# A change to a kernel

A Trainium2 kernel in raw Bass. Each change is traced through the code before it is run; then its result is given, and at the end why.

## The inputs

From the reference program:

~~~python
D_MODEL = 1024
BATCH = 1
SEQ = 1024
DEPTH = 1
DEC_BATCH = 8
DEC_SEQ = 1
PAST_LEN = 8192
PAGE_SIZE = 128
N_META = 16
RMS_EPS = 1e-6
MLA_HEADS = 16
Q_LORA = 384
KV_LORA = 256
NOPE_DIM = 64
ROPE_DIM = 32
V_DIM = D_MODEL // MLA_HEADS
ROPE_THETA = 10000.0
Q_BLOCK = 128
MLA_SCALE = (NOPE_DIM + ROPE_DIM) ** -0.5
NEG_BIG = -1e30
GDN_HEADS = 8
GDN_DK = 128
GDN_DV = D_MODEL // GDN_HEADS
GDN_KEY = GDN_HEADS * GDN_DK
GDN_VAL = GDN_HEADS * GDN_DV
GDN_QKV = 2 * GDN_KEY + GDN_VAL
CONV_W = 4
CHUNK = 64
N_GROUPS = 4
EXPERTS_PER_GROUP = 8
N_EXPERTS = N_GROUPS * EXPERTS_PER_GROUP
TOP_K = 2
D_EXPERT = 256
MOE_BLOCK = 128
OFF_KV = Q_LORA
OFF_QKV = OFF_KV + KV_LORA + ROPE_DIM
OFF_Z = OFF_QKV + GDN_QKV
OFF_B = OFF_Z + GDN_VAL
OFF_A = OFF_B + GDN_HEADS
OFF_GM = OFF_A + GDN_HEADS
OFF_GG = OFF_GM + D_MODEL
D_IN = OFF_GG + D_MODEL
IN_SPLITS = [OFF_KV, OFF_QKV, OFF_Z, OFF_B, OFF_A, OFF_GM, OFF_GG]
kernel_name = 'hybrid_mla_gdn_hmoe_step'
~~~

The reference program's inputs, by name, type and shape:

~~~text
x_prompt: float32 [1, 1024, 1024]
x_sample: float32 [8, 1, 1024]
cache_kv_latent: float32 [1, 640, 128, 256]
cache_k_rope: float32 [1, 640, 128, 32]
page_table: int32 [8, 64]
state_conv: float32 [1, 8, 3, 3072]
state_gdn: float32 [1, 8, 8, 128, 128]
meta_tokens: float32 [16, 1024]
norm_mix: float32 [1, 1024]
w_in: float32 [1, 1024, 6832]
q_norm: float32 [1, 384]
w_uq: float32 [1, 384, 16, 96]
kv_norm: float32 [1, 256]
w_uk: float32 [1, 256, 16, 64]
w_uv: float32 [1, 256, 16, 64]
conv_w: float32 [1, 4, 3072]
a_log: float32 [1, 8]
dt_bias: float32 [1, 8]
gdn_norm: float32 [1, 128]
w_out: float32 [1, 1024, 1024]
norm_ffn: float32 [1, 1024]
w_group: float32 [1, 1024, 4]
b_group: float32 [1, 4]
w_router: float32 [1, 1024, 32]
b_router: float32 [1, 32]
w_gate: float32 [1, 32, 1024, 256]
w_up: float32 [1, 32, 1024, 256]
w_down: float32 [1, 32, 256, 1024]
norm_final: float32 [1024]
~~~

## The kernel

This version passes the check below. Parts that the changes do not touch are left out, as marked.

~~~python
from contextlib import ExitStack
import concourse.bass as bass
from concourse import mybir
F32 = mybir.dt.float32
I32 = mybir.dt.int32
F32R = mybir.dt.float32r
BF16 = mybir.dt.bfloat16
ALU = mybir.AluOpType
ACT = mybir.ActivationFunctionType
AX_X = mybir.AxisListType.X
P = 128
D = 1024
KD = D // P
NS = 8
META = 16
SEQ = 1024
PROMPT = META + SEQ
ROWS = NS + PROMPT
HEAD_ROWS = NS + META
NT = 1 + SEQ // P
TILES = [(0, HEAD_ROWS)] + [(HEAD_ROWS + P * i, P) for i in range(NT - 1)]
CHUNKS = [(NS, META)] + TILES[1:]
EPS = 1e-6
HEADS = 16
QL = 384
KQ = QL // P
CL = 256
NOPE = 64
ROPE = 32
HALF = ROPE // 2
QK = NOPE + ROPE
# ... lines 32 to 44 left out
EXPERTS = GROUPS * PER_GROUP
DE = 256
BLOCKS = (2 * ROWS + EXPERTS * (P - 1) + P - 1) // P
SLOTS = BLOCKS * P
BANK = 512
# ... lines 50 to 64 left out
    def sb(self, name, shape, dt=F32):
        return self.stack.enter_context(self.nc.sbuf_tensor(name, shape, dt))
    def ps(self, name, shape):
        return self.stack.enter_context(self.nc.psum_tensor(name, shape, F32))
    def sem(self, name):
        self.sems.append(self.nc.alloc_semaphore(name=name))
        return self.sems[-1]
# ... lines 72 to 77 left out
def chained(eng, sem):
    count = [0]
    def link(ins):
        count[0] += 1
        ins.then_inc(sem, 1)
        eng.wait_ge(sem, count[0])
# ... lines 84 to 88 left out
        last = nc.tensor.matmul(out, lhs[a], rhs[b], start=(start and i == 0), stop=(stop and i == 2))
    return last
def load_constants(k):
# ... lines 92 to 98 left out
    with k.scope() as s:
        rows = s.sb("vec_rows", [P, P])
# ... lines 101 to 103 left out
        with nc.Block() as block:
            @block.sync
            def _(sp):
# ... lines 107 to 109 left out
                sp.dma_start(rows[V_CONV:V_MIX, :], d["conv_w"].rearrange("a w (j p) -> (a w j) p", p=P)).then_inc(c_loaded, 16)
                sp.dma_start(rows[V_MIX:V_Q, :], d["norm_mix"].rearrange("a (j p) -> (a j) p", p=P)).then_inc(c_loaded, 16)
                sp.dma_start(rows[V_Q:V_GDN, :], d["q_norm"].rearrange("a (j p) -> (a j) p", p=P)).then_inc(c_loaded, 16)
                sp.dma_start(rows[V_GDN:V_GDN + 1, :], d["gdn_norm"]).then_inc(c_loaded, 16)
            @block.vector
            def _(dve):
# ... lines 116 to 118 left out
                nc.vector.memset(rows[:], 0.0).then_inc(c_zero, 1)
# ... lines 120 to 122 left out
            def _(pe):
                pe.wait_ge(c_loaded, 6 * 16)
                nc.tensor.transpose(turned[:], rows[:], k.ident[:]).then_inc(c_turned, 1)
def normalise_input(k):
    nc, d = k.nc, k.dram
    with k.scope() as s:
# ... lines 129 to 135 left out
        zeroed, masked, hi_kept, lo_made = (s.sem(f"na_{n}") for n in ("zeroed", "masked", "hi_kept", "lo_made"))
        squared, meaned, inverted, rooted, scaled, turn_done, kept = (s.sem(f"na_{n}") for n in (
            "squared", "meaned", "inverted", "rooted", "scaled", "turned", "kept"))
        with nc.Block() as block:
            @block.sync
            def _(sp):
                for t, (r0, n) in enumerate(TILES):
# ... lines 143 to 145 left out
                    if t == 0:
                        sp.dma_start(x[0:NS, 0, :], d["x_sample"].rearrange("b t d -> (b t) d")).then_inc(loaded[0], 16)
                        sp.dma_start(x[NS:HEAD_ROWS, 0, :], d["meta_tokens"]).then_inc(loaded[0], 16)
# ... lines 149 to 151 left out
            def _(pool):
                nc.gpsimd.memset(k.qd[:, 0, :], 0.0)
                nc.gpsimd.memset(k.kvd[:, 0, :], 0.0).then_inc(zeroed, 1)
            @block.scalar
            def _(act):
# ... lines 157 to 160 left out
                def keep_hi(t):
                    r0, n = TILES[t]
                    act.wait_ge(masked, t + 1)
                    nc.scalar.copy(k.hT_hi[:, :, r0:r0 + n], m[:, :, 0:n]).then_inc(hi_kept, 1)
# ... lines 165 to 175 left out
            def _(dve):
# ... lines 177 to 189 left out
                for t, (r0, n) in enumerate(TILES):
                    dve.wait_ge(squared, t + 1)
                    nc.vector.tensor_scalar(mean[0:n, t:t + 1], ss[0:n, t:t + 1], 1.0 / D, EPS,
                                            ALU.mult, ALU.add).then_inc(meaned, 1)
# ... lines 194 to 213 left out
def project_input(k):
    nc, d = k.nc, k.dram
    w_in = d["w_in"][0].rearrange("(c p) n -> p c n", p=P)
    projT = d["projT"].rearrange("(g c) p t -> g p c t", c=4)
    with k.scope() as s:
# ... lines 219 to 229 stand in the diff
                (OFF_BA, 2 * GH, [(r0, n, t) for t, (r0, n) in enumerate(CHUNKS)] + [(0, NS, NT)],
                 lambda n, t: k.ba[0:n, t, :])]
        token_units = sum(len(j[2]) for j in jobs)
        assert token_units % 2 == 0
        J = len(jobs)
        runs = [(OFF_QKV, 0, 2, ACT.Copy), (OFF_QKV + 2 * BANK, 2, 4, ACT.Copy), (OFF_QKV + 6 * BANK, 6, 2, ACT.Silu), (OFF_G, 8, 4, ACT.Sigmoid)]
        with nc.Block() as block:
            @block.sync
            def _(sp):
                def load(before, c0, n, first):
                    for x in range(4):
                        if not first or x >= 2:
                            sp.wait_ge(w_split, before * 4 + (x - 1))
                        sp.dma_start(piece[:, x % 2, :, 0:n], w_in[:, 2 * x:2 * x + 2, bass.ds(c0, n)]).then_inc(piece_loaded[x % 2], 16)
                for i, (c0, n, tiles, _) in enumerate(jobs):
                    load(i, c0, n, i == 0)
                for c0, g0, ng, _ in runs:
                    with sp.Fori(0, ng // 2) as i:
# ... lines 248 to 250 left out
            def _(pe):
# ... lines 252 to 262 left out
                for _, g0, ng, _ in runs:
                    with pe.Fori(0, ng // 2) as i:
                        for h in range(2):
                            slot = (J + h) % 2
# ... lines 267 to 276 left out
            def _(dve):
                def split_weights(slot, n, before):
                    for x in range(4):
# ... lines 280 to 286 left out
                        nc.vector.tensor_tensor(w_lo[:, slot, 2 * x:2 * x + 2, 0:n], mine, m[:, :, 0:n], ALU.subtract).then_inc(w_split, 1)
# ... lines 288 to 291 left out
                for _, g0, ng, _ in runs:
                    with dve.Fori(0, ng // 2) as i:
                        for h in range(2):
                            dve.wait_ge(acc_ready, i * 8 + (token_units + 4 * (g0 + h - 1)))
                            split_weights((J + h) % 2, BANK, i * 2 + (J + g0 + h))
            @block.scalar
            def _(act):
                unit = 0
                for i, (c0, n, tiles, to) in enumerate(jobs):
                    for r0, m, t in tiles:
                        act.wait_ge(acc_ready, unit + 1)
                        nc.scalar.activation(to(m, t), acc[0:m, unit % 2, 0, 0:n], ACT.Copy).then_inc(acc_kept, 1)
                        unit += 1
                for _, g0, ng, func in runs:
                    with act.Fori(0, ng // 2) as i:
                        for h in range(2):
                            if g0:
                                act.wait_ge(stored[h], i * 16 + 16 * (g0 // 2))
                            for c4 in range(4):
                                u = 4 * (g0 + h) + c4
                                act.wait_ge(acc_ready, i * 8 + (token_units + u + 1))
                                for b, (a0, a1) in enumerate(SPANS):
                                    last = nc.scalar.activation(out[:, h, c4, a0:a1], acc[:, u % 2, b, 0:a1 - a0], func)
# ... lines 315 to 323 stand in the diff
                            pool.wait_ge(acc_kept, i * 8 + (token_units + 4 * (g0 + h) + 4))
                            pool.dma_start(projT[bass.ds(i * 2 + (g0 + h), 1)].rearrange("g p c t -> p (g c) t"),
                                           out[:, h]).then_inc(stored[h], 16)
# ... lines 327 to 332 stand in the diff
        state_rows = s.sb("cv_state_rows", [3 * NS, 3 * D])
        stateT = s.sb("cv_stateT", [P, GC, 3 * NS])
        x = s.sb("cv_x", [P, 4, ROWS])
        y = s.sb("cv_y", [P, 4, ROWS])
        tail = s.sb("cv_tail", [NS, 3 * D])
        tail_p = s.sb("cv_tail_p", [3, 3 * D])
        norm = s.sb("cv_norm", [P, 4, ROWS])
        tail_ps = s.ps("cv_tail_ps", [NS, 2, BANK])
        sum_ps = s.ps("cv_sum_ps", [P, 2, 3, BANK])
# ... lines 342 to 354 left out
        with nc.Block() as block:
# ... lines 356 to 369 left out
            def _(dve):
# ... lines 371 to 380 left out
                for j in range(GC):
# ... lines 382 to 386 left out
                    for i in range(3):
# ... lines 388 to 391 left out
                        nc.vector.scalar_tensor_tensor(out=yj[:, 0:NS], in0=earlier(j, 2 - i), scalar=w(j, 2 - i),
                                                       in1=yj[:, 0:NS], op0=ALU.mult, op1=ALU.add).then_inc(
# ... lines 394 to 421 left out
            def _(pe):
# ... lines 423 to 438 left out
                for j in range(GC):
# ... lines 440 to 443 left out
                    nc.tensor.transpose(tail_ps[0:3, j % 2, P:2 * P], x[:, j % 4, ROWS - 3:], k.ident[:]).then_inc(tail_turned, 1)
                    if j in BATCH:
                        sums(BATCH[j])
def gdn_gates(k):
    nc, d = k.nc, k.dram
    NB = NT + 1
    with k.scope() as s:
# ... lines 451 to 456 left out
        loaded, step, acted = s.sem("gg_loaded"), s.sem("gg_step"), s.sem("gg_acted")
        sums = s.sem("gg_sums")
        sums_kept, diffed = s.sem("gg_sums_kept"), s.sem("gg_diffed")
        with nc.Block() as block:
# ... lines 461 to 494 left out
            def _(pe):
# ... lines 496 to 499 left out
                nc.tensor.matmul(t_ps[:, 0, :], k.ones[0:META, :], k.g[0:META, 0, :], start=True, stop=True).then_inc(sums, 1)
def gdn_prompt(k):
    nc, d = k.nc, k.dram
    with k.scope() as s:
        levels = s.sb("gp_levels", [P, 7, P])
        S = s.sb("gp_state", [P, GH, DK])
# ... lines 506 to 509 left out
        consts, zeroed = s.sem("gp_consts"), s.sem("gp_zeroed")
# ... lines 511 to 527 left out
        with nc.Block() as block:
# ... lines 529 to 541 left out
            def _(pe):
# ... lines 543 to 547 left out
                for c in range(NT):
# ... lines 549 to 581 left out
                    for l in range(1, LV[c]):
# ... lines 583 to 598 left out
                        if l == 2:
# ... lines 600 to 602 left out
                            else:
                                pe.wait_ge(zeroed, 1)
# ... lines 605 to 625 left out
            def _(dve):
                nc.vector.memset(S[:], 0.0).then_inc(zeroed, 1)
                dve.wait_ge(consts, 16)
                for c in range(NT):
# ... lines 630 to 647 left out
                    nc.vector.tensor_tensor(ktok[0:n], ps[0][0:n], k.left[0:n, c, :].unsqueeze(2).to_broadcast([n, GH, P]), ALU.mult).then_inc(ktok_kept, 1)
# ... lines 649 to 655 left out
                    for l in range(1, LV[c]):
# ... lines 657 to 663 left out
                        if l == 2:
# ... lines 665 to 668 left out
                            nc.vector.tensor_tensor(r[0:n], r[0:n], k.beta[0:n, c, :].unsqueeze(2).to_broadcast([n, GH, P]), ALU.mult).then_inc(r_ready, 1)
# ... lines 670 to 672 left out
                    nc.vector.tensor_tensor(S[:], decayed[:], ps[2][:], ALU.add).then_inc(S_ready, 1)
            @block.gpsimd
            def _(pool):
                pool.wait_ge(consts, 16)
                pool.wait_ge(zeroed, 1)
                for c in range(NT):
                    sl, n = cols(c)
                    pool.wait_ge(local, 4 * c + 4)
                    for l in range(LV[c]):
# ... lines 682 to 686 left out
                        nc.gpsimd.tensor_tensor(B[0:n, :, 0:n], LT[0:n, :, 0:n],
                                                levels[0:n, l, 0:n].unsqueeze(1).to_broadcast([n, GH, n]), ALU.mult).then_inc(masked, 1)
                        if l == 1:
                            pool.wait_ge(exps, 2 * c + 1)
                            for i, to in ((GH, kg), (0, qg)):
                                nc.gpsimd.tensor_tensor(to[:, :, 0:n], k.convT[:, i:i + GH, sl], row_exp[:, :, 0:n], ALU.mult).then_inc(scaled_k, 1)
                        if l == 2:
                            if c:
                                pool.wait_ge(S_ready, c)
                            nc.gpsimd.tensor_tensor(decayed[:], S[:], k.total_exp[:, c, :].unsqueeze(2).to_broadcast([P, GH, DK]), ALU.mult).then_inc(S_decayed, 1)
# ... lines 697 to 718 left out
def gdn_sample(k):
# ... lines 720 to 722 left out
    with k.scope() as s:
        S = k.sample_state
# ... lines 725 to 734 left out
        rows = s.ps("gs_rows", [pairs, 2, P])
        upd = s.ps("gs_upd", [P, 2, 4, P])
        loaded, stored = s.sem("gs_loaded"), s.sem("gs_stored")
        pe_step, step, scaled, owned, updated, added = (s.sem(f"gs_{n}") for n in ("pe_step", "step", "scaled", "owned", "updated", "added"))
        with nc.Block() as block:
# ... lines 740 to 749 left out
            def _(pe):
# ... lines 751 to 753 left out
                nc.tensor.transpose(rows[:, 0, :], kq[:, 0], k.ident[:]).then_inc(pe_step, 1)
# ... lines 755 to 759 left out
                nc.tensor.transpose(rows[:, 1, :], delta[:], k.ident[:]).then_inc(pe_step, 1)
# ... lines 761 to 766 left out
            def _(pool):
                pool.wait_ge(step, 2)
                pool.wait_ge(pe_step, 2)
                for h in range(GH):
                    nc.gpsimd.tensor_tensor(S[:, :, h, :], S[:, :, h, :], gb[:, 0, h, :].unsqueeze(2).to_broadcast([P, NS, DK]), ALU.mult).then_inc(scaled, 1)
            @block.vector
            def _(dve):
# ... lines 774 to 792 left out
                V.tensor_tensor(oT[:], qs[:], t[:], ALU.add).then_inc(step, 1)
                dve.wait_ge(pe_step, 3)
                V.tensor_copy(drow[:], rows[:, 1, :]).then_inc(step, 1)
                dve.wait_ge(step, 7)
                def pick(g):
                    if g >= 2:
                        dve.wait_ge(updated, g - 1)
                    V.tensor_tensor(own[:, g % 2], drow[:].unsqueeze(1).to_broadcast([pairs, 4, P]),
                                    k.ident[0:pairs, 4 * g:4 * g + 4].unsqueeze(2).to_broadcast([pairs, 4, P]), ALU.mult).then_inc(owned, 1)
                pick(0)
                for g in range(N4):
# ... lines 804 to 809 left out
                    V.tensor_tensor(mine, mine, upd[:, g % 2], ALU.add).then_inc(added, 1)
# ... lines 811 to 816 left out
        squared, summed, logged, rooted, step, done = (s.sem(f"ge_{n}") for n in ("squared", "summed", "logged", "rooted", "step", "done"))
# ... lines 818 to 875 left out
def mla_latents(k):
    nc, d = k.nc, k.dram
    with k.scope() as s:
# ... lines 879 to 886 left out
        loaded, step, acted, turn_done, turn_kept = (s.sem(f"ml_{n}") for n in ("loaded", "step", "acted", "turned", "kept"))
        stored = s.sem("ml_stored")
        with nc.Block() as block:
            @block.sync
            def _(sp):
# ... lines 892 to 896 left out
                for c in range(KQ):
                    sp.dma_start(k.wuq[:, c, :, 0:QK], d["w_uq"][0, c * P:(c + 1) * P]).then_inc(k.w_loaded, 16)
                sp.dma_start(k.wuk[:], d["w_uk"][0].rearrange("(c p) h n -> p c (h n)", p=P)).then_inc(k.w_loaded, 16)
                sp.dma_start(k.turns_of[NOPE:P, :], d["c_ropeT"]).then_inc(k.w_loaded, 16)
                sp.wait_ge(step, 7)
                lat, ro = kvd[:, :, 0:CL], pad[:, :, NOPE:QK]
                for name, src, w in (("latent", lat, CL), ("rope", ro, ROPE)):
                    op, os = d[f"new_{name}_prompt"][0, 0], d[f"new_{name}_sample"][0, :, 0, :]
                    sp.dma_start(os, src[0:NS, 0, :]).then_inc(stored, 16)
                    sp.dma_start(op[0:META], src[NS:HEAD_ROWS, 0, :]).then_inc(stored, 16)
                    sp.dma_start(op[META:].rearrange("(t p) c -> p t c", p=P), src[:, 1:, :]).then_inc(stored, 16)
                sp.wait_ge(stored, 16 * 6)
            @block.vector
            def _(dve):
# ... lines 911 to 915 left out
                cos, sin = rope[:, :, 0:HALF], rope[:, :, HALF:ROPE]
# ... lines 917 to 932 left out
                for t, (r0, n) in enumerate(TILES):
# ... lines 934 to 937 left out
                    nc.vector.tensor_tensor(k.qlT[:, :, r0:r0 + n], bank[:, 1, 0:KQ * P].rearrange("p (c r) -> p c r", c=KQ)[:, :, 0:n],
                                            k.vecT[:, V_Q:V_GDN].unsqueeze(2).to_broadcast([P, KQ, n]), ALU.mult).then_inc(turn_kept, 1)
            @block.scalar
            def _(act):
                act.wait_ge(step, 1)
                act.wait_ge(loaded, 64)
                at = 0
                for t, (r0, n) in enumerate(TILES):
                    for i, (src, w) in enumerate(((kvd, CL), (qd, QL))):
                        if at:
                            act.wait_ge(acted, at)
# ... lines 949 to 953 left out
            def _(pe):
                pe.wait_ge(step, 7)
                for t, (r0, n) in enumerate(TILES):
# ... lines 957 to 961 left out
                    nc.tensor.transpose(bank[0:QK, 0, 2 * P:2 * P + n], pad[0:n, t, :], eye)
                    for c in range(KQ):
                        last = nc.tensor.transpose(bank[:, 1, c * P:c * P + n], qd[0:n, t, c * P:(c + 1) * P], eye)
                    last.then_inc(turn_done, 1)
def attend_prompt(k):
    nc, d = k.nc, k.dram
    PAIRS = HEADS // 2
    PER = 2 * NT
# ... lines 970 to 999 stand in the diff
            hp, i = divmod(u, PER)
            t, a = divmod(i, 2)
            n = CHUNKS[t][1]
            kl = META + P * t
            base = 0 if a == 0 else 3 * BANK - max(0, kl - 2 * BANK)
            return hp, t, a, n, kl, base
# ... lines 1006 to 1011 left out
        def keys(j):
            return (0, META) if j == 0 else (META + P * (j - 1), P)
        def pieces(a, b):
            while a < b:
                e = min(b, (a // BANK + 1) * BANK)
                yield a, e
                a = e
# ... lines 1019 to 1026 stand in the diff
                def load(hp):
                    sp.dma_start(gm[:, hp % 2, NS:], d["projT"][GM0 + hp, :, NS:]).then_inc(pair_loaded[hp % 2], 16)
                    sp.dma_start(mix[:, hp % 2, NS:], d["mixT"][hp, :, NS:]).then_inc(pair_loaded[hp % 2], 16)
                sp.dma_start(future32[:], d["c_future"]).then_inc(loaded, 16)
                load(0)
                load(1)
                for hp in range(PAIRS):
                    sp.wait_ge(mixed, NT * (hp + 1))
                    sp.dma_start(d["mixT"][hp, :, NS:], mix[:, hp % 2, NS:]).then_inc(pair_stored[hp % 2], 16)
                    if hp + 2 < PAIRS:
                        sp.wait_ge(pair_stored[hp % 2], 16 * (hp // 2 + 1))
                        load(hp + 2)
                for i in range(2):
                    sp.wait_ge(pair_stored[i], 16 * PAIRS // 2)
            @block.gpsimd
# ... lines 1042 to 1060 stand in the diff
                    mixes[0] += 1
                    pool.wait_ge(gated, w + 1)
                    pool.wait_ge(roped, turns[0])
                    mine = mix[:, hp % 2, r0:r0 + n]
                    nc.gpsimd.tensor_tensor(mine, mine, og[:, w % 2, 0:n], ALU.add).then_inc(mixed, 1)
                for i in range(4):
# ... lines 1067 to 1077 stand in the diff
                    if u >= 5 and u % 2 == 1:
                        mix_in((u - 5) // 2)
# ... lines 1080 to 1102 stand in the diff
                                nc.tensor.matmul(mid[:, a * HEAD_ROWS:(a + 1) * HEAD_ROWS], k.wuq[:, c, 2 * hp + a, :], k.qlT[:, c, 0:HEAD_ROWS],
                                                 start=(c == 0), stop=(c == KQ - 1))
                        for c in range(2):
                            last = nc.tensor.matmul(mid[:, 2 * HEAD_ROWS:2 * HEAD_ROWS + META], k.wuk[:, c, hp * P:(hp + 1) * P], k.latT[:, c, NS:HEAD_ROWS],
                                                    start=(c == 0), stop=(c == 1))
                    last.then_inc(mid_made, 1)
                def make_values(j):
# ... lines 1110 to 1113 left out
                    for b in range(2):
                        for c in range(2):
                            last = nc.tensor.matmul(sc[0:n, 3 * (j % 2) + b, :], k.latT[:, c, r0:r0 + n], k.wuv[:, c, b * BANK:(b + 1) * BANK],
                                                    start=(c == 0), stop=(c == 1))
                    last.then_inc(v_made, 1)
                def scores(u, middle):
                    hp, t, a, n, kl, base = shape(u)
                    r0, slot = CHUNKS[t][0], 2 * (hp % 2) + a
# ... lines 1122 to 1128 stand in the diff
                            last = nc.tensor.matmul(scf[0:n, x:e], eye[0:n, 0:n], future[0:n, x - m0:e - m0], start=False, stop=True, skip_group_check=True)
                    return last
                def has_middle(u):
                    return shape(u)[4] > 2 * BANK
# ... lines 1133 to 1142 left out
                def values(w):
                    hp, t = divmod(w, NT)
# ... lines 1145 to 1148 left out
                    for j in range(t + 1):
                        kn = keys(j)[1]
                        for a in range(2):
                            h = 2 * hp + a
                            last = nc.tensor.matmul(op[a * NOPE:(a + 1) * NOPE, 0:n], val[0:kn, j, h * NOPE:(h + 1) * NOPE],
# ... lines 1154 to 1157 left out
                for j in range(NT):
                    make_values(j)
                    if j < STEPS:
# ... lines 1161 to 1164 left out
                pe.wait_ge(eyes, 1)
                for u in range(U + 3):
                    if 2 <= u < U + 2:
                        turn(u - 2)
# ... lines 1169 to 1177 stand in the diff
                        if not has_middle(u):
                            last.then_inc(scored, 1)
                        if step_of(u):
                            make(*step_of(u))
                    if u >= 4 and u % 2 == 0:
                        values((u - 4) // 2)
# ... lines 1184 to 1217 stand in the diff
                    dve.wait_ge(scored, u + 1)
                    nc.vector.reduce_max(mx[0:n, i:i + 1], scf[0:n, base:base + kl], AX_X).then_inc(maxed, 1)
                    dve.wait_ge(maxed, u + 1)
                    nc.vector.tensor_scalar(nm[0:n, i:i + 1], mx[0:n, i:i + 1], -MLA_SCALE, None, ALU.mult).then_inc(negated, 1)
                def normalise(u):
                    hp, t, a, n, kl, base = shape(u)
# ... lines 1224 to 1228 left out
                def gate(w):
                    hp, t = divmod(w, NT)
# ... lines 1231 to 1240 left out
                for j in range(NT):
                    n = CHUNKS[j][1]
                    dve.wait_ge(v_made, j + 1)
                    nc.vector.tensor_copy(val[0:n, j, 0:BANK], sc[0:n, 3 * (j % 2), :]).then_inc(v_kept_v, 1)
                    if j < STEPS:
# ... lines 1246 to 1252 left out
                        softmax_max(u)
                        if step_of(u):
                            take(*step_of(u))
# ... lines 1256 to 1275 stand in the diff
                    for g in range(first[u], first[u + 1]):
                        x0, x1 = groups[g][1:]
                        act.wait_ge(p_turned, g + 1)
                        if w >= 2 and g == first[u]:
                            act.wait_ge(valued, w - 1)
                        if x0 == 0:
                            last = nc.scalar.copy(pT[0:META, w % 2, a, 0, 0:n], tp[0:META, g % 2, 0, 0:n])
                        lo = max(x0, 1)
                        if x1 > lo:
                            last = nc.scalar.copy(pT[:, w % 2, a, lo:x1, 0:n], tp[:, g % 2, lo - x0:x1 - x0, 0:n])
                        last.then_inc(pT_kept, 1)
                act.wait_ge(k.w_loaded, 16 * 6)
                w = k.wuq[:].rearrange("p c h n -> p (c h) n")
                nc.scalar.copy(w[:, :, QK:QK + HALF], w[:, :, NOPE + HALF:QK])
                nc.scalar.copy(w[:, :, QK + HALF:P], w[:, :, NOPE:NOPE + HALF]).then_inc(swapped, 1)
                for j in range(NT):
                    n = CHUNKS[j][1]
                    act.wait_ge(v_made, j + 1)
                    nc.scalar.copy(val[0:n, j, BANK:], sc[0:n, 3 * (j % 2) + 1, :]).then_inc(v_kept_a, 1)
                    if j < STEPS:
                        take(0, j)
                for u in range(U + 2):
                    if u >= 2:
                        keep_turned(u - 2)
                    if u < U:
                        hp, t, a, n, kl, base = shape(u)
# ... lines 1302 to 1309 left out
def attend_sample(k):
    nc, d = k.nc, k.dram
    R = 8
    G = PAGES * PAGE // (P * R)
    STEPS = 2 * G
    W = HEADS
    with k.scope() as s:
# ... lines 1317 to 1329 left out
        wuk = spare[:, 0:2 * HEADS * NOPE].rearrange("p (c n) -> p c n", c=2)
# ... lines 1331 to 1343 left out
        sc = s.ps("as_s", [P, 2, BANK])
        pp = s.ps("as_pp", [P, R, P])
        vp = s.ps("as_v", [P, BANK])
        scf = sc[:].rearrange("p a n -> p (a n)")
# ... lines 1348 to 1357 left out
        with nc.Block() as block:
            @block.sync
            def _(sp):
                sp.dma_start(table[:], d["page_table"].rearrange("b n -> (b n)").partition_broadcast(P)).then_inc(placed, 16)
                sp.dma_start(place[:], d["c_place"]).then_inc(placed, 16)
                sp.dma_start(wuk, d["w_uk"][0].rearrange("(c p) h n -> p c (h n)", p=P)).then_inc(loaded, 16)
# ... lines 1364 to 1371 left out
            def _(pool):
# ... lines 1373 to 1379 left out
                for t in range(STEPS):
# ... lines 1381 to 1389 left out
                    for b4 in range(4):
                        b = 4 * (t % 2) + b4
                        at = bass.IndirectOffsetOnAxis(ap=rows_of[:, t // 2, b:b + 1], axis=0)
                        nc.gpsimd.indirect_dma_start(out=lat[:, t % 3, b4, :], out_offset=None, in_=lat_rows, in_offset=at).then_inc(pages[t % 3], 16)
                        nc.gpsimd.indirect_dma_start(out=rop[:, t % 3, b4, :], out_offset=None, in_=rop_rows, in_offset=at).then_inc(pages[t % 3], 16)
                regroup(STEPS - 1)
            def chunk_kept(eng, g):
                half, c = divmod(g, 9)
                if c % 2 == 0:
                    eng.wait_ge(kept_a, 5 * half + c // 2 + 1)
                else:
                    eng.wait_ge(kept_v, 4 * half + c // 2 + 1)
            @block.tensor
            def _(pe):
# ... lines 1404 to 1417 left out
                nc.tensor.transpose(vp[0:ROPE, 272:272 + NS], k.new_row[:, CL:CK], k.ident[0:NS, 0:NS]).then_inc(set_pe, 1)
# ... lines 1419 to 1437 left out
                def score(t, half):
                    q = t % 2
                    pe.wait_ge(kept_a, 10 * t + 5 * half + 5)
                    pe.wait_ge(kept_v, 8 * t + 4 * half + 4)
# ... lines 1442 to 1502 left out
            def _(dve):
# ... lines 1504 to 1507 left out
                for i in range(4):
                    rows = slice(32 * i, 32 * i + 32)
# ... lines 1510 to 1512 left out
                for i in range(4):
                    rows = slice(32 * i, 32 * i + 32)
# ... lines 1515 to 1517 left out
                nc.vector.tensor_scalar(rows_of[:], gap[:], float(PAGE // R), place[:, 1:2], ALU.mult, ALU.add).then_inc(rows_made, 1)
# ... lines 1519 to 1521 left out
                for u in range(8):
                    dve.wait_ge(set_pe, u + 1)
                    nc.vector.tensor_copy(wukT[:, 2 * u:2 * u + 2, :], tp[0:NOPE, u % 2, :].rearrange("p (h c) -> p h c", h=2)).then_inc(setup, 1)
# ... lines 1525 to 1531 left out
                def keep(t, half):
                    for c in range(1, 9, 2):
                        g = 18 * t + 9 * half + c
                        dve.wait_ge(turned, g + 1)
                        if t:
                            dve.wait_ge(scored, 2 * (t - 1) + half + 1)
                        nc.vector.tensor_copy(cT[:, half, c, :], tp[:, g % 3, :]).then_inc(kept_v, 1)
# ... lines 1539 to 1548 left out
                def collect(t):
                    q, x = t % 2, (t // 2) % 2
                    dve.wait_ge(pv_done, t + 1)
                    nc.vector.scalar_tensor_tensor(out=acc[:, q, :], in0=acc[:, q, :], scalar=corr[:, q, x:x + 1], in1=vp[:, 0:CL],
                                                   op0=ALU.mult, op1=ALU.add).then_inc(acc_kept, 1)
                for t in range(STEPS):
# ... lines 1555 to 1561 left out
                    nc.vector.reduce_max(mh[:, 0:1], sc[:, 0, :], AX_X).then_inc(halfmax, 1)
# ... lines 1563 to 1565 left out
                    nc.vector.reduce_max(mh[:, 1:2], sc[:, 1, :], AX_X).then_inc(halfmax, 1)
# ... lines 1567 to 1580 left out
                dve.wait_ge(acc_kept, STEPS)
# ... lines 1582 to 1603 left out
            def _(act):
                def keep(t, half):
                    for c in range(0, 9, 2):
                        g = 18 * t + 9 * half + c
                        act.wait_ge(turned, g + 1)
                        if t:
                            act.wait_ge(scored, 2 * (t - 1) + half + 1)
                        nc.scalar.copy(cT[:, half, c, :], tp[:, g % 3, :]).then_inc(kept_a, 1)
                def keep_p(t):
# ... lines 1613 to 1615 left out
                    nc.scalar.copy(pT[:, 0:4, :], pp[:, 0:4, :]).then_inc(p_kept_a, 1)
                for t in range(STEPS):
# ... lines 1618 to 1626 left out
                    nc.scalar.activation(pr[:], scf, ACT.Exp, bias=nm[:, q, x:x + 1], scale=MLA_SCALE, accum_out=rs[:, q, x:x + 1]).then_inc(expd, 1)
# ... lines 1628 to 1632 left out
def project_output(k):
    nc, d = k.nc, k.dram
    NL = GROUPS + EXPERTS
    with k.scope() as s:
# ... lines 1637 to 1655 left out
        with nc.Block() as block:
            @block.sync
            def _(sp):
                def load_x(t):
                    if t == 0:
                        sp.dma_start(x[0:NS, 0, :], d["x_sample"].rearrange("b t d -> (b t) d")).then_inc(x_loaded[0], 16)
                        sp.dma_start(x[NS:HEAD_ROWS, 0, :], d["meta_tokens"]).then_inc(x_loaded[0], 16)
# ... lines 1663 to 1667 left out
                def load_mix(i):
                    a, e = MIX_PARTS[i]
                    rows = slice(TILES[a][0], TILES[e - 1][0] + TILES[e - 1][1])
                    sp.dma_start(mix[:, :, rows], d["mixT"][:, :, rows].rearrange("c p r -> p c r")).then_inc(mix_loaded[i], 16)
# ... lines 1672 to 1736 left out
            def _(dve):
                nc.vector.memset(k.logits[:], 0.0)
                dve.wait_ge(loaded, 16 * 5)
                def keep_logits(t):
                    n = TILES[t][1]
                    dve.wait_ge(routed, t + 1)
                    nc.vector.tensor_tensor(k.logits[0:n, t, :], lps[0:n, 0:NL], br[0:n, :], ALU.add).then_inc(logits_kept, 1)
# ... lines 1744 to 1781 left out
def route(k):
    nc, d = k.nc, k.dram
    with k.scope() as s:
        before = s.sb("ro_before", [P, P])
# ... lines 1786 to 1788 left out
        zero = s.sb("ro_zero", [P, BLOCKS], I32)
# ... lines 1790 to 1793 left out
        base = s.sb("ro_base", [P, NT + 1, EXPERTS])
# ... lines 1795 to 1801 left out
        loaded, step, acted, summed = s.sem("ro_loaded"), s.sem("ro_step"), s.sem("ro_acted"), s.sem("ro_summed")
        exps_asked, weights_asked, counted, placed = (s.sem(f"ro_{n}") for n in ("exps_asked", "weights_asked", "counted", "placed"))
        cleared, zeroed, scattered = s.sem("ro_cleared"), s.sem("ro_zeroed"), s.sem("ro_scattered")
# ... lines 1805 to 1899 left out
def experts(k):
# ... lines 1901 to 1905 left out
    with k.scope() as s:
# ... lines 1907 to 1929 left out
        def turns(eng, body):
# ... lines 1931 to 2065 left out
def combine(k):
    nc, d = k.nc, k.dram
    with k.scope() as s:
# ... lines 2069 to 2075 left out
        half, added, squared, meaned, inverted, rooted, normed = (s.sem(f"co_{n}") for n in (
# ... lines 2077 to 2153 left out
        k.q0T = k.sb("q0T", [QK, HEADS, NS])
        k.new_row = k.sb("new_row", [NS, CK])
        with k.scope() as s:
            k.latT = s.sb("latT", [P, 2, ROWS])
            k.qlT = s.sb("qlT", [P, KQ, ROWS])
            k.ropeT = s.sb("ropeT", [QK, ROWS])
            k.turns_of = s.sb("turns_of", [P, ROWS])
            k.wuq = s.sb("wuq", [P, KQ, HEADS, P])
            k.wuk = s.sb("wuk", [P, 2, HEADS * NOPE])
# ... lines 2163 to 2171 left out
        k.turns = k.sb("turns", [1, 1], I32)
# ... lines 2173 to 2199 left out
    for t, (r0, n) in enumerate(TILES):
# ... lines 2201 to 2238 left out
~~~

## The check

Each version is built for the chip and then run in the instruction-level simulator with its race detector on. The run must end, and the outputs must be finite and agree with the reference within bounds. A version can fail by a data race, a semaphore race, a deadlock, NaN or inf, wrong values, a read of memory that it has not written, or a refusal by the build. The simulator fills memory that was never written with NaN and refuses most reads of bytes that still belong to an earlier tile.

## Change 1, to the kernel above

~~~diff
--- before.py
+++ after.py
@@ -219,11 +219,13 @@
         w_hi, w_lo = (s.sb(f"pi_w_{n}", [P, 2, KD, BANK], F32R) for n in ("hi", "lo"))
         piece, m = s.sb("pi_piece", [P, 2, 2, BANK]), s.sb("pi_m", [P, 2, BANK])
         out = s.sb("pi_out", [P, 2, 4, ROWS])
+        zero = s.sb("pi_zero", [P, P])
         acc = s.ps("pi_acc", [P, 2, 3, BANK])
         piece_loaded = [s.sem(f"pi_piece_loaded{i}") for i in range(2)]
         acc_ready, acc_kept = s.sem("pi_acc_ready"), s.sem("pi_acc_kept")
         stored = [s.sem(f"pi_stored{i}") for i in range(2)]
         latents_out, masked, w_split = s.sem("pi_latents_out"), s.sem("pi_masked"), s.sem("pi_w_split")
+        zero_made, zeroed = s.sem("pi_zero_made"), s.sem("pi_zeroed")
         whole = [(r0, n, t) for t, (r0, n) in enumerate(TILES)]
         jobs = [(0, QL, whole, lambda n, t: k.qd[0:n, t, :]),
                 (QL, CK, whole, lambda n, t: k.kvd[0:n, t, :]),
@@ -315,9 +317,14 @@
                                 last.then_inc(acc_kept, 1)
             @block.gpsimd
             def _(pool):
+                nc.gpsimd.memset(zero[:], 0.0).then_inc(zero_made, 1)
                 pool.wait_ge(acc_kept, 2 * NT)
                 pool.dma_start(d["latents"][:, :, 0:QL], k.qd[:]).then_inc(latents_out, 16)
                 pool.dma_start(d["latents"][:, :, QL:], k.kvd[:]).then_inc(latents_out, 16)
+                pool.wait_ge(zero_made, 1)
+                with pool.Fori(2 * ROWS // P, BLOCKS) as b:
+                    pool.dma_start(d["expert_out"][bass.ds(b * P, P), :].rearrange("p (x n) -> p x n", n=P),
+                                   zero[:].unsqueeze(1).to_broadcast([P, D // P, P])).then_inc(zeroed, 16)
                 for _, g0, ng, _ in runs:
                     with pool.Fori(0, ng // 2) as i:
                         for h in range(2):
@@ -327,6 +334,7 @@
                 for h in range(2):
                     pool.wait_ge(stored[h], 16 * 6)
                 pool.wait_ge(latents_out, 32)
+                pool.wait_ge(zeroed, 16 * (BLOCKS - 2 * ROWS // P))
 def convolve(k):
     nc, d = k.nc, k.dram
     with k.scope() as s:
@@ -970,30 +978,28 @@
     U = PAIRS * PER
     W = PAIRS * NT
     STEPS = 7
-    STEP_AT = {2: 0, 3: 1, 4: 2, 5: 3, 6: 4, 8: 5, 10: 6}
+    STEP_AT = {2: 0, 3: 1, 4: 2, 5: 3, 6: 4, 7: 5, 8: 6}
+    STEP_BANK = (2, 1, 4, 2, 1, 4, 2)
     HALVES = [(HEAD_ROWS, HEAD_ROWS + BANK), (HEAD_ROWS + BANK, ROWS)]
     with k.scope() as s:
         val = s.sb("at_val", [P, NT, D])
-        qT = s.sb("at_qT", [QK, 4, ROWS])
+        qT = s.sb("at_qT", [P, 4, ROWS])
         keyT = s.sb("at_keyT", [QK, 4, PROMPT])
         future32, future, eye = s.sb("at_future32", [P, P]), s.sb("at_future", [P, P], BF16), s.sb("at_eye", [P, P], BF16)
         gm, mix = s.sb("at_gm", [P, 2, ROWS]), s.sb("at_mix", [P, 2, ROWS])
         p = s.sb("at_p", [P, 3, PROMPT])
         pT = s.sb("at_pT", [P, 2, 2, NT, P])
         og = s.sb("at_og", [P, 2, P])
-        tc, ts = (s.sb(f"at_{n}", [P, 2, BANK]) for n in ("tc", "ts"))
-        zero = s.sb("at_zero", [P, P])
+        tc, ts = (s.sb(f"at_{n}", [QK, BANK]) for n in ("tc", "ts"))
         mx, nm, l, il = (s.sb(f"at_{n}", [P, 2]) for n in ("mx", "nm", "l", "il"))
         sc = s.ps("at_sc", [P, 5, BANK])
         scf = sc[:].rearrange("p b n -> p (b n)")
-        mid = sc[:, 2, :]
         tp = s.ps("at_tp", [P, 2, 4, P])
         op = s.ps("at_op", [P, BANK])
         loaded, eyes, swapped, spread = (s.sem(f"at_{n}") for n in ("loaded", "eyes", "swapped", "spread"))
         pair_loaded, pair_stored = ([s.sem(f"at_{n}{i}") for i in range(2)] for n in ("pair_loaded", "pair_stored"))
         v_made, v_kept_a, v_kept_v = (s.sem(f"at_{n}") for n in ("v_made", "v_kept_a", "v_kept_v"))
-        mid_made, mid_kept_a, mid_kept_v, roped = (s.sem(f"at_{n}") for n in ("mid_made", "mid_kept_a", "mid_kept_v", "roped"))
-        zero_made, zeroed = s.sem("at_zero_made"), s.sem("at_zeroed")
+        mid_made, mid_kept_a, mid_kept_v, half_roped, roped = (s.sem(f"at_{n}") for n in ("mid_made", "mid_kept_a", "mid_kept_v", "half_roped", "roped"))
         scored, maxed, negated, expd, inverted, normed = (s.sem(f"at_{n}") for n in ("scored", "maxed", "negated", "expd", "inverted", "normed"))
         p_turned, pT_kept, valued, gated, mixed = (s.sem(f"at_{n}") for n in ("p_turned", "pT_kept", "valued", "gated", "mixed"))
         def shape(u):
@@ -1019,8 +1025,12 @@
         def step_of(u):
             hp, i = divmod(u, PER)
             return (hp + 1, STEP_AT[i]) if i in STEP_AT and hp + 1 < PAIRS else None
-        def rope_step(hp, step):
-            return 5 * hp + (step if step < 4 else 4)
+        def mid_of(hp, step):
+            return sc[:, STEP_BANK[step] if hp else 2, :]
+        def wait_kept(eng, hp, step):
+            eng.wait_ge(mid_kept_a, STEPS * hp + step + 1)
+            if hp or step > 3:
+                eng.wait_ge(mid_kept_v, 2 * hp + min(2, max(0, step - 3)))
         with nc.Block() as block:
             @block.sync
             def _(sp):
@@ -1042,19 +1052,28 @@
             def _(pool):
                 mixes, turns = [0], [0]
                 def turn_rope(hp, step):
-                    r = rope_step(hp, step)
-                    turns[0] += 1
+                    slot = 2 * (hp % 2)
+                    pool.wait_ge(mid_kept_a, STEPS * hp + step + 1)
                     if mixes[0]:
                         pool.wait_ge(mixed, mixes[0])
-                    pool.wait_ge(mid_kept_v, STEPS * hp + step + 1)
+                    if turns[0]:
+                        pool.wait_ge(roped, turns[0])
                     if step < 4:
-                        a, half = divmod(step, 2)
-                        c0, c1 = HALVES[half]
-                        nc.gpsimd.tensor_tensor(qT[NOPE:QK, 2 * (hp % 2) + a, c0:c1], tc[NOPE:QK, r % 2, 0:c1 - c0], ts[NOPE:QK, r % 2, 0:c1 - c0], ALU.add).then_inc(roped, 1)
+                        c0, c1 = HALVES[step % 2]
+                        x, y = (qT[rows, slot + step // 2, c0:c1] for rows in (slice(NOPE, QK), slice(QK, P)))
+                        cos, sin = k.turns_of[NOPE:QK, c0:c1], k.turns_of[QK:P, c0:c1]
+                        z, zs = (v[NOPE:QK, :] for v in (tc, ts))
                     else:
-                        x, y = (v[NOPE:QK, r % 2, 0:2 * HEAD_ROWS].rearrange("p (a r) -> p a r", a=2) for v in (tc, ts))
-                        nc.gpsimd.tensor_tensor(k.q0T[NOPE:QK, 2 * hp:2 * hp + 2, :], x[:, :, 0:NS], y[:, :, 0:NS], ALU.add)
-                        nc.gpsimd.tensor_tensor(qT[NOPE:QK, 2 * (hp % 2):2 * (hp % 2) + 2, 0:HEAD_ROWS], x, y, ALU.add).then_inc(roped, 1)
+                        x, y = (qT[rows, slot:slot + 2, 0:HEAD_ROWS] for rows in (slice(NOPE, QK), slice(QK, P)))
+                        cos, sin = (k.turns_of[rows, 0:HEAD_ROWS].unsqueeze(1).to_broadcast([ROPE, 2, HEAD_ROWS]) for rows in (slice(NOPE, QK), slice(QK, P)))
+                        z, zs = (v[NOPE:QK, 0:2 * HEAD_ROWS].rearrange("p (a r) -> p a r", a=2) for v in (tc, ts))
+                    nc.gpsimd.tensor_tensor(z, x, cos, ALU.mult).then_inc(half_roped, 1)
+                    nc.gpsimd.tensor_tensor(zs, y, sin, ALU.mult).then_inc(half_roped, 1)
+                    turns[0] += 1
+                    pool.wait_ge(half_roped, 2 * turns[0])
+                    if step == 6:
+                        nc.gpsimd.tensor_tensor(k.q0T[NOPE:QK, 2 * hp:2 * hp + 2, :], z[:, :, 0:NS], zs[:, :, 0:NS], ALU.add)
+                    nc.gpsimd.tensor_tensor(x, z, zs, ALU.add).then_inc(roped, 1)
                 def mix_in(w):
                     hp, t = divmod(w, NT)
                     r0, n = CHUNKS[t]
@@ -1067,11 +1086,6 @@
                     last = nc.gpsimd.tensor_copy(keyT[NOPE:QK, i, :], k.ropeT[NOPE:QK, NS:])
                 last.then_inc(spread, 1)
                 pool.wait_ge(spread, 1)
-                nc.gpsimd.memset(zero[:], 0.0).then_inc(zero_made, 1)
-                pool.wait_ge(zero_made, 1)
-                with pool.Fori(2 * ROWS // P, BLOCKS) as b:
-                    pool.dma_start(d["expert_out"][bass.ds(b * P, P), :].rearrange("p (x n) -> p x n", n=P),
-                                   zero[:].unsqueeze(1).to_broadcast([P, D // P, P])).then_inc(zeroed, 16)
                 for step in (0, 1, 2, 3, 6):
                     turn_rope(0, step)
                 for u in range(U + 4):
@@ -1080,23 +1094,26 @@
                     step = step_of(u) if u < U else None
                     if step and step[1] not in (4, 5):
                         turn_rope(*step)
-                pool.wait_ge(zeroed, 16 * (BLOCKS - 2 * ROWS // P))
             @block.tensor
             def _(pe):
                 def make(hp, step):
-                    at = STEPS * hp + step
-                    if at:
-                        pe.wait_ge(mid_kept_a, at)
-                        pe.wait_ge(mid_kept_v, at)
+                    mid = mid_of(hp, step)
+                    if hp and step >= 3:
+                        wait_kept(pe, hp, step - 3)
+                    elif step:
+                        if hp == 0:
+                            wait_kept(pe, hp, step - 1)
+                    elif hp:
+                        wait_kept(pe, hp - 1, STEPS - 1)
                     if step < 4:
                         a, half = divmod(step, 2)
                         c0, c1 = HALVES[half]
                         for c in range(KQ):
-                            last = nc.tensor.matmul(mid[:], k.wuq[:, c, 2 * hp + a, :], k.qlT[:, c, c0:c1], start=(c == 0), stop=(c == KQ - 1))
+                            last = nc.tensor.matmul(mid, k.wuq[:, c, 2 * hp + a, :], k.qlT[:, c, c0:c1], start=(c == 0), stop=(c == KQ - 1))
                     elif step < 6:
                         c0, c1 = HALVES[step - 4]
                         for c in range(2):
-                            last = nc.tensor.matmul(mid[:], k.wuk[:, c, hp * P:(hp + 1) * P], k.latT[:, c, c0:c1], start=(c == 0), stop=(c == 1))
+                            last = nc.tensor.matmul(mid, k.wuk[:, c, hp * P:(hp + 1) * P], k.latT[:, c, c0:c1], start=(c == 0), stop=(c == 1))
                     else:
                         for a in range(2):
                             for c in range(KQ):
@@ -1122,7 +1139,7 @@
                     for x, e in pieces(base, base + kl):
                         if (x // BANK == 2) != middle:
                             continue
-                        last = nc.tensor.matmul(scf[0:n, x:e], qT[:, slot, r0:r0 + n], keyT[:, slot, x - base:e - base], start=True, stop=False, skip_group_check=True)
+                        last = nc.tensor.matmul(scf[0:n, x:e], qT[0:QK, slot, r0:r0 + n], keyT[:, slot, x - base:e - base], start=True, stop=False, skip_group_check=True)
                     m0 = base + kl - n
                     for x, e in pieces(m0, m0 + n):
                         if (x // BANK == 2) == middle:
@@ -1169,9 +1186,10 @@
                     if u < U:
                         hp, t, a = shape(u)[0:3]
                         if t == 0 and a == 0:
-                            pe.wait_ge(mid_kept_a, STEPS * (hp + 1))
-                            pe.wait_ge(mid_kept_v, STEPS * (hp + 1))
+                            wait_kept(pe, hp, STEPS - 1)
                             pe.wait_ge(roped, 5 * (hp + 1))
+                        if t == 4 and hp + 1 < PAIRS:
+                            wait_kept(pe, hp + 1, 4 + a)
                         if u >= 2:
                             pe.wait_ge(expd, u - 1)
                         last = scores(u, False)
@@ -1184,34 +1202,17 @@
                     if u < U and has_middle(u):
                         pe.wait_ge(expd, u)
                         if hp + 1 < PAIRS:
-                            pe.wait_ge(mid_kept_a, STEPS * (hp + 2))
-                            pe.wait_ge(mid_kept_v, STEPS * (hp + 2))
+                            wait_kept(pe, hp + 1, STEPS - 1)
                         scores(u, True).then_inc(scored, 1)
             @block.vector
             def _(dve):
                 def take(hp, step):
-                    at = STEPS * hp + step
-                    dve.wait_ge(mid_made, at + 1)
-                    slot = 2 * (hp % 2)
-                    if step < 4:
-                        r = rope_step(hp, step)
-                        c0, c1 = HALVES[step % 2]
-                        if r >= 2:
-                            dve.wait_ge(roped, r - 1)
-                        nc.vector.tensor_tensor(tc[NOPE:QK, r % 2, :], mid[NOPE:QK, :], k.turns_of[NOPE:QK, c0:c1], ALU.mult)
-                        nc.vector.tensor_tensor(ts[NOPE:QK, r % 2, :], mid[QK:P, :], k.turns_of[QK:P, c0:c1], ALU.mult).then_inc(mid_kept_v, 1)
-                    elif step < 6:
-                        c0, c1 = HALVES[step - 4]
-                        nc.vector.tensor_copy(keyT[0:NOPE, slot + 1, c0 - NS:c1 - NS], mid[NOPE:P, :]).then_inc(mid_kept_v, 1)
-                    else:
-                        r = rope_step(hp, step)
-                        if r >= 2:
-                            dve.wait_ge(roped, r - 1)
-                        for to, rows in ((tc, slice(NOPE, QK)), (ts, slice(QK, P))):
-                            nc.vector.tensor_tensor(to[NOPE:QK, r % 2, 0:2 * HEAD_ROWS].rearrange("p (a r) -> p a r", a=2),
-                                                    mid[rows, 0:2 * HEAD_ROWS].rearrange("p (a r) -> p a r", a=2),
-                                                    k.turns_of[rows, 0:HEAD_ROWS].unsqueeze(1).to_broadcast([ROPE, 2, HEAD_ROWS]), ALU.mult)
-                        nc.vector.tensor_copy(keyT[0:NOPE, slot + 1, 0:META], mid[NOPE:P, 2 * HEAD_ROWS:2 * HEAD_ROWS + META]).then_inc(mid_kept_v, 1)
+                    if step not in (4, 5):
+                        return
+                    mid = mid_of(hp, step)
+                    c0, c1 = HALVES[step - 4]
+                    dve.wait_ge(mid_made, STEPS * hp + step + 1)
+                    nc.vector.tensor_copy(keyT[0:NOPE, 2 * (hp % 2) + 1, c0 - NS:c1 - NS], mid[NOPE:P, :]).then_inc(mid_kept_v, 1)
                 def softmax_max(u):
                     hp, t, a, n, kl, base = shape(u)
                     i = u % 2
@@ -1256,20 +1257,21 @@
             @block.scalar
             def _(act):
                 def take(hp, step):
-                    at = STEPS * hp + step
-                    act.wait_ge(mid_made, at + 1)
+                    mid = mid_of(hp, step)
+                    act.wait_ge(mid_made, STEPS * hp + step + 1)
                     slot = 2 * (hp % 2)
                     if step < 4:
                         c0, c1 = HALVES[step % 2]
-                        nc.scalar.copy(qT[0:NOPE, slot + step // 2, c0:c1], mid[0:NOPE, :]).then_inc(mid_kept_a, 1)
+                        nc.scalar.copy(qT[:, slot + step // 2, c0:c1], mid).then_inc(mid_kept_a, 1)
                     elif step < 6:
                         c0, c1 = HALVES[step - 4]
                         nc.scalar.copy(keyT[0:NOPE, slot, c0 - NS:c1 - NS], mid[0:NOPE, :]).then_inc(mid_kept_a, 1)
                     else:
-                        q = mid[0:NOPE, 0:2 * HEAD_ROWS].rearrange("p (a r) -> p a r", a=2)
-                        nc.scalar.copy(qT[0:NOPE, slot:slot + 2, 0:HEAD_ROWS], q)
-                        nc.scalar.copy(k.q0T[0:NOPE, 2 * hp:2 * hp + 2, :], q[:, :, 0:NS])
-                        nc.scalar.copy(keyT[0:NOPE, slot, 0:META], mid[0:NOPE, 2 * HEAD_ROWS:2 * HEAD_ROWS + META]).then_inc(mid_kept_a, 1)
+                        q = mid[:, 0:2 * HEAD_ROWS].rearrange("p (a r) -> p a r", a=2)
+                        nc.scalar.copy(k.q0T[0:NOPE, 2 * hp:2 * hp + 2, :], q[0:NOPE, :, 0:NS])
+                        for a in range(2):
+                            nc.scalar.copy(keyT[0:NOPE, slot + a, 0:META], mid[a * NOPE:(a + 1) * NOPE, 2 * HEAD_ROWS:2 * HEAD_ROWS + META])
+                        nc.scalar.copy(qT[:, slot:slot + 2, 0:HEAD_ROWS], q).then_inc(mid_kept_a, 1)
                 def keep_turned(u):
                     n = shape(u)[3]
                     w, a = divmod(u, 2)
~~~

### Trace

1. The diff, in order.
- `project_input` gains `pi_zero` (512 bytes per partition) and sems `zero_made`, `zeroed`. Its Pool block gains a memset, a Fori of DMAs into `expert_out`, and a final wait.
- `attend_prompt` names: `STEP_AT` moves steps 5 and 6 to i=7 and 8. `STEP_BANK` is new. `qT` grows to 128 partitions, `tc`/`ts` become single-buffered, and `at_zero` and `mid` go.
- `mid_of` and `wait_kept` replace `rope_step`.
- Pool: `turn_rope` does both multiplies and the add. The zeroing leaves.
- PE: `make` gets new banks and waits. Scores read `qT[0:QK]`. There is a wait at t == 4.
- DVE: `take` keeps only steps 4 and 5. ACT: `take` copies all 128 partitions and both META key parts.

2. Zeroing. ROWS = 8+16+1024 = 1048, so `2 * ROWS // P` = 16. BLOCKS = (2096+4064+127)//128 = 49, giving 33 DMAs. The final wait is 16*33 = 528, which matches. `memset(...).then_inc(zero_made, 1)` is followed by `pool.wait_ge(zero_made, 1)` before the DMAs read the tile. The DMAs share one semaphore, but only the full total is awaited, so no partial count can mislead. The tile outlives them because the wait stands before the block ends. `expert_out` is now zeroed earlier; the printed lines show no other writer between the two functions.

3. Space. `project_input` grows by 512 bytes. The visible tiles of that scope are 65536+8192+4096+33536+512 = 111872. The persistent tiles are partly left out, so the total cannot be formed, and the growth is small. In `attend_prompt` use falls. PSUM stays 5+2+1 = 8 banks.

4. Banks of the scores. kl = 16+128t. For t ≤ 3, kl ≤ 400: a=0 sits in bank 0, a=1 in bank 3. At t=4, kl = 528: a=0 reaches bank 1 and a=1 (1536..2064) reaches bank 4. At t=8, kl = 1040: a=0 reaches bank 2, and a=1 starts at 1520 in bank 2.

5. Does a projection step meet scores in its bank? With hp ≥ 1 in `make`, step 1 goes to bank 1 at i=3 with no explicit wait. The last scores there were i=16 of the pair before. PE has passed `pe.wait_ge(expd, u - 1)`, so every unit through i=1 of this pair is read. Step 2 in bank 4 at i=4 follows i=17 the same way, and step 0 in bank 2 at i=2 has expd through i=0. An exp needs the negated max, so the DVE read is also finished.

6. Reuse among steps. Step 3 (bank 2) waits for step 0: `mid_kept_a` ≥ 7hp+1. Step 4 (bank 1) waits for step 1, step 5 (bank 4) for step 2, step 6 (bank 2) for step 3. Step 0 waits for the pair before: a ≥ 7hp, v ≥ 2(hp-1)+2 = 2hp. For pair 0 all are in bank 2. Step 5 waits a ≥ 5, v ≥ 1, and step 6 waits a ≥ 6, v ≥ 2. These equal DVE's two increments per pair.

7. Scores after steps. Bank 1 is first needed at i=8, after step 4 was made at i=6. `if t == 4 and hp + 1 < PAIRS: wait_kept(pe, hp + 1, 4 + a)` gives a ≥ 7(hp+1)+5, v ≥ 2(hp+1)+1 for a=0, and +6, +2 for a=1, where step 5 left bank 4. Bank 2 at t=8 waits for step 6. The last pair makes no next steps and skips both.

8. First pair: could step 1 of pair 1 (u=3) overwrite bank 1 while ACT still copies values j=8? Banks 3*(j%2)+1 are ACT's. At u=3 PE has expd ≥ 2, and ACT issued those exps after the value copies. The Trainium skill's PSUM page calls the ScalarE queue strict FIFO. The same holds for bank 4 and j=7 at u=4. The direct waits near the value loop are left out.

9. Simultaneous readers of a bank. In steps 4 and 5 ACT reads partitions 0:64 and DVE 64:128. By the skill's PSUM page a collision needs the same bank and the same 32-partition quadrant, so these are apart. In steps 0 to 3 and 6 only ACT reads.

10. `turn_rope` by hand, hp 0, step 0. Pool waits `mid_kept_a` ≥ 1. x = `qT[64:96, 0, 24:536]`, y = `qT[96:128, 0, 24:536]`. The multiplies write `tc` and `ts` on 64:96, each incrementing `half_roped`. Turn 1 waits 2, then adds in place with `roped` = 1. Step 1: `roped` ≥ 1 before `tc` is rewritten, `half_roped` ≥ 4. Step 6 is turn 5: `half_roped` ≥ 10, `roped` = 5, which matches PE's 5*(hp+1). The last pair reaches 40 and 80. The waits also cover the skill's GPSIMD warning that consecutive Pool instructions are no barrier between cores, which matters since y on 96:128 feeds `ts` on 64:96.

11. Is that shifted Pool multiply legal? Both inputs start at 96, the output at 64, all quadrant starts of 32 partitions, all in SBUF. The Trainium skill does not say that a GPSIMD output must start where its inputs do. This remains a residual risk.

12. Who makes `turns_of` visible to Pool? ACT waits `k.w_loaded` ≥ 96 before any `take`, and Pool waits on ACT's `mid_kept_a`; the load is ordered transitively. Partitions 64:128 are the loaded ones.

13. Overwrites in `qT`. ACT now writes rows 64:128 as well. Slot 2*(hp%2) was last used by pair hp-2: Pool's reads there ended in `roped` ≥ 5(hp-1), awaited by PE before scoring that pair, and PE's reads precede the `mid_made` that ACT awaits. Columns 24:536, 536:1048 and 0:24 do not overlap, so ACT's next step leaves Pool's columns alone.

14. Step 6 on ACT: `q0T[0:64]`, `keyT[0:64, slot + a, 0:16]`, then `qT[:, ..., 0:24]` with the increment last on a FIFO engine. DVE's former META copy is thus replaced under the same name. Pool writes `q0T[64:96]` from `z[:, :, 0:8]` before the in-place add. The operand shapes agree.

15. Could the earlier steps deadlock? PE at i=8 needs ACT's and DVE's take of step 4, issued for unit i=6, and at i=9 those of step 5, issued for i=7. Both need scores and turns PE already issued. The gate lines are left out; the values they can need, up to PE's even u before, are made by then. No cycle shows.

16. Forecast. No fault follows from the printed lines. The riskiest new access is step 1 or 4 writing bank 1 between scores, closed by `expd` at u - 1 on one side and `wait_kept(pe, hp + 1, 4 + a)` on the other. What remains is the partition-shifted Pool operand and the unseen lines. A pass is expected.

Verdict before the run: it passes the check (chance of passing: 83 in 100).

### Result

The version passed the check. It also gave the right result on a Trainium2 chip.

## Why change 1 passed

A near version failed with a data race:

~~~text
PsumBankConflict: PSUM bank conflict (core 0): Activation READ(at_sc) and the earlier DVE READ(at_sc) both use PSUM bank 2, partitions 64-95, and nothing orders them: the earlier instruction is DVE instruction #880 and engine Activation is only synchronized with DVE instructions through #878.
Prior Instruction I-13506 : DVE TensorCopy wait:S[at_mid_made]>=7 out=[dt.float32@at_keyT_set+1040:[[4160, 64], [1, 16]]] in=[dt.float32@at_sc_set+164912:[[2560, 64], [1, 16]]]  update:S[at_mid_kept_v]++1
Current Instruction I-14961 : ACT TensorCopy out=[dt.float32@at_qT_set:[[4192, 128], [1048, 2], [1, 24]]] in=[dt.float32@at_sc_set+1024:[[2560, 128], [1, 48]]]  update:S[at_mid_kept_a]++1
~~~

From that version to this one:

~~~diff
--- before.py
+++ after.py
@@ -1031,5 +1031,5 @@
             eng.wait_ge(mid_kept_a, STEPS * hp + step + 1)
             if hp or step > 3:
-                eng.wait_ge(mid_kept_v, 3 * hp + max(0, step - 3))
+                eng.wait_ge(mid_kept_v, 2 * hp + min(2, max(0, step - 3)))
         with nc.Block() as block:
             @block.sync
@@ -1208,14 +1208,10 @@
             def _(dve):
                 def take(hp, step):
-                    if step < 4:
+                    if step not in (4, 5):
                         return
                     mid = mid_of(hp, step)
+                    c0, c1 = HALVES[step - 4]
                     dve.wait_ge(mid_made, STEPS * hp + step + 1)
-                    slot = 2 * (hp % 2) + 1
-                    if step < 6:
-                        c0, c1 = HALVES[step - 4]
-                        nc.vector.tensor_copy(keyT[0:NOPE, slot, c0 - NS:c1 - NS], mid[NOPE:P, :]).then_inc(mid_kept_v, 1)
-                    else:
-                        nc.vector.tensor_copy(keyT[0:NOPE, slot, 0:META], mid[NOPE:P, 2 * HEAD_ROWS:2 * HEAD_ROWS + META]).then_inc(mid_kept_v, 1)
+                    nc.vector.tensor_copy(keyT[0:NOPE, 2 * (hp % 2) + 1, c0 - NS:c1 - NS], mid[NOPE:P, :]).then_inc(mid_kept_v, 1)
                 def softmax_max(u):
                     hp, t, a, n, kl, base = shape(u)
@@ -1274,5 +1270,6 @@
                         q = mid[:, 0:2 * HEAD_ROWS].rearrange("p (a r) -> p a r", a=2)
                         nc.scalar.copy(k.q0T[0:NOPE, 2 * hp:2 * hp + 2, :], q[0:NOPE, :, 0:NS])
-                        nc.scalar.copy(keyT[0:NOPE, slot, 0:META], mid[0:NOPE, 2 * HEAD_ROWS:2 * HEAD_ROWS + META])
+                        for a in range(2):
+                            nc.scalar.copy(keyT[0:NOPE, slot + a, 0:META], mid[a * NOPE:(a + 1) * NOPE, 2 * HEAD_ROWS:2 * HEAD_ROWS + META])
                         nc.scalar.copy(qT[:, slot:slot + 2, 0:HEAD_ROWS], q).then_inc(mid_kept_a, 1)
                 def keep_turned(u):
~~~

The easiest place to break was projection step 6 in `sc` bank 2. ACT now copies the query on all 128 partitions: `nc.scalar.copy(qT[:, slot:slot + 2, 0:HEAD_ROWS], q)`. In the near version, DVE also copied the second head's META keys from `mid[NOPE:P, 2 * HEAD_ROWS:2 * HEAD_ROWS + META]`. Both engines waited only for `mid_made`, so nothing ordered one read against the other.

The message names exactly this pair. The DVE TensorCopy waits for `at_mid_made` >= 7 (pair 0, step 6) and writes `at_keyT_set+1040`, slot 1. The ACT TensorCopy writes `at_qT_set` on 128 partitions. Their columns, 48 to 63 and 0 to 47, are disjoint. The skill's PSUM page still counts two reads in one bank and quadrant as a collision, and the message names bank 2, partitions 64-95.

This version has `if step not in (4, 5): return` in DVE's `take`. ACT makes both META copies with `for a in range(2)`, so step 6 has one reader. DVE then increments `mid_kept_v` twice per pair, and `2 * hp + min(2, max(0, step - 3))` matches that. In steps 4 and 5, ACT reads partitions 0 to 63 and DVE 64 to 127, which are different quadrants.

The kernel before the change let DVE read bank 2 in step 6 too, but its ACT read only `mid[0:NOPE, ...]`.

The trace in hindsight. The forecast was right. Step 9 decided it with "In steps 0 to 3 and 6 only ACT reads"; step 14 named the moved META copy, and the counts in step 6 recompute correctly.

Step 10 is false in "which matters since `y` on 96:128 feeds `ts` on 64:96". The Q7 cores are counted from each operand's start partition, so the first 16 partitions of `x`, `y` and the output belong to the same core. That shift creates no cross-core read.

The result settles step 11's doubt: the Pool multiply with inputs starting at 96 and output at 64 built and gave right values in the simulator and on the chip. Steps 8 and 15 rested partly on left-out lines: the waits near the value loop, ACT's `take` calls in the unit loop, and the gate.

To carry over. When one engine's PSUM copy is widened to more partitions, list every other engine's read of that bank by 32-partition quadrant and find the wait between them, even for read against read on disjoint columns. When a reader is dropped, recount the semaphore totals that included it.
